# A change to a kernel

A Trainium2 kernel in Tile. Each change is traced through the code before it is run; then its result is given, and at the end why.

## The inputs

From the reference program:

~~~python
D_MODEL = 1024
BATCH = 1
SEQ = 256
DEPTH = 2
N_MIXERS = 4
RMS_EPS = 1e-6
ROPE_THETA = 500000.0
ROPE_FRACTION = 4
A_HEADS = 8
A_HEAD_DIM = D_MODEL // A_HEADS
MOBA_BLOCK = 256
MOBA_TOPK = 3
MOBA_QCHUNK = 16
B_HEADS = 8
B_HEAD_DIM = D_MODEL // (2 * B_HEADS)
B_QBLOCK = 128
SUBLN_EPS = 1e-5
C_WIDTH = D_MODEL
C_BLOCKS = 8
C_BLOCK_DIM = C_WIDTH // C_BLOCKS
C_CONV = 4
LRU_C = 8.0
D_HEADS = 4
D_QK_DIM = D_MODEL // D_HEADS
D_V_DIM = 2 * D_QK_DIM
RET_CHUNK = 128
RET_THETA = 10000.0
GN_EPS = 1e-5
D_FF = 2816
FFN_CONV = 3
kernel_name = "hybrid_moba_diffattn_rglru_retention_trunk"
~~~

The reference program's inputs, by name, type and shape:

~~~text
x: float32 [1, 256, 1024]
norm_mix_g: float32 [2, 1024]
norm_ffn_g: float32 [2, 1024]
norm_final_g: float32 [1024]
a_w_in: float32 [1, 1024, 3072]
a_w_out: float32 [1, 1024, 1024]
b_w_in: float32 [1, 1024, 3072]
b_w_out: float32 [1, 1024, 1024]
b_lam_q1: float32 [1, 64]
b_lam_k1: float32 [1, 64]
b_lam_q2: float32 [1, 64]
b_lam_k2: float32 [1, 64]
b_subln_g: float32 [1, 128]
c_w_in: float32 [0, 1024, 2048]
c_conv_w: float32 [0, 4, 1024]
c_conv_b: float32 [0, 1024]
c_w_a: float32 [0, 8, 128, 128]
c_b_a: float32 [0, 8, 128]
c_w_x: float32 [0, 8, 128, 128]
c_b_x: float32 [0, 8, 128]
c_lambda: float32 [0, 1024]
c_w_out: float32 [0, 1024, 1024]
d_w_in: float32 [0, 1024, 6144]
d_gn_g: float32 [0, 2048]
d_w_out: float32 [0, 2048, 1024]
ffn_w_in: float32 [2, 1024, 5632]
ffn_conv_w: float32 [2, 3, 2816]
ffn_conv_b: float32 [2, 2816]
ffn_w_out: float32 [2, 2816, 1024]
~~~

## The kernel

This version passes the check below.

~~~python
import math
from contextlib import ExitStack
import concourse.bass as bass
import concourse.tile as tile
from concourse import mybir
from concourse._compat import with_exitstack
from concourse.masks import make_identity
F32 = mybir.dt.float32
F32R = mybir.dt.float32r
AF = mybir.ActivationFunctionType
ALU = mybir.AluOpType
PSUM = bass.MemoryType.PSUM
D = 1024
S = 256
NT = S // 128
KT = D // 128
DEPTH = 2
D_FF = 2816
NP = D_FF // 256
RMS_EPS = 1e-6
SUBLN_EPS = 1e-5
LAM_INIT = 0.8 - 0.6 * math.exp(-0.3)
NEG = -1e30
CH = 2048
PER_LAYER = 16 + 3 * NP
ROT = (16, 8)
PRE = 10
@with_exitstack
def tile_trunk(
    ctx: ExitStack,
    tc: tile.TileContext,
    x: bass.AP,
    wts: bass.AP,
    gains: bass.AP,
    conv: bass.AP,
    lams: bass.AP,
    subln: bass.AP,
    rope: bass.AP,
    out: bass.AP,
):
    nc = tc.nc
    const = ctx.enter_context(tc.tile_pool(name="const", bufs=1))
    wpool = ctx.enter_context(tc.tile_pool(name="wpool", bufs=5))
    work = ctx.enter_context(tc.tile_pool(name="work", bufs=2))
    psum = ctx.enter_context(tc.tile_pool(name="psum", bufs=4, space=PSUM))
    ctx.enter_context(tc.manual_schedule())
    def acc():
        return psum.tile([128, 512], F32, name="acc")
    def wk():
        return psum.tile([128, 512], F32, name="wk")
    def arena(shape, dt=F32):
        t = work.tile([128, 1024], F32, name="arena", bufs=10)
        n = 1
        for s in shape:
            n *= s
        t = t[:, :n]
        if dt != F32:
            t = t.bitcast(dt)
        letters = "abcd"[:len(shape)]
        pat = f"p ({' '.join(letters)}) -> p {' '.join(letters)}"
        return t.rearrange(pat, **{c: s for c, s in zip(letters[:-1], shape[:-1])})
    h = [const.tile([128, D], F32, name=f"h{t}") for t in range(NT)]
    for i in range(2):
        nc.sync.dma_start(h[0][:, i * 512:(i + 1) * 512], x[0:128, i * 512:(i + 1) * 512])
    g_tiles = {}
    def load_gain(i):
        row = work.tile([1, D], F32, name="grow", bufs=1)
        nc.sync.dma_start(row, gains[i:i + 1, :])
        g_tiles[i] = work.tile([128, D], F32, name="gain", bufs=2)
        nc.gpsimd.partition_broadcast(g_tiles[i], row)
    cm05 = const.tile([128, 4], F32, name="cm05")
    nc.gpsimd.memset(cm05, -0.5)
    warm = const.tile([128, 4], F32, name="warm")
    nc.scalar.activation(warm, cm05, AF.Exp)
    ident = const.tile([128, 128], F32, name="ident")
    make_identity(nc, ident)
    load_gain(0)
    raws, WH, WL = {}, {}, {}
    n_chunks = DEPTH * PER_LAYER
    state = {"dma": 0, "split": 0}
    def dma_upto(n):
        while state["dma"] <= min(n, n_chunks - 1):
            c = state["dma"]
            r = wpool.tile([128, CH], F32, name="raw", bufs=3)
            if c < 2:
                for i in range(2):
                    nc.sync.dma_start(r[:, i * 1024:(i + 1) * 1024], wts[c, :, i * 1024:(i + 1) * 1024])
                    if c == 0 and i == 0:
                        nc.sync.dma_start(h[1], x[128:256, :])
            else:
                nc.sync.dma_start(r, wts[c])
            raws[c] = r
            state["dma"] += 1
    def split_upto(n):
        while state["split"] < min(n, 2 * n_chunks):
            c, i = divmod(state["split"], 2)
            if i == 0:
                dma_upto(c)
                WH[c] = wpool.tile([128, CH], F32R, name="wh")
                WL[c] = wpool.tile([128, CH], F32R, name="wl")
            s = slice(i * 1024, (i + 1) * 1024)
            r = raws[c][:, s]
            nc.scalar.copy(WH[c][:, s], r)
            nc.vector.tensor_tensor(WL[c][:, s], r, WH[c][:, s].bitcast(F32), op=ALU.subtract)
            state["split"] += 1
            if i == 1:
                raws.pop(c)
                dma_upto(c + 3)
    def pump(c):
        return [(2, lambda: split_upto(2 * c + 1)), (14, lambda: split_upto(2 * c + 2))]
    dma_upto(1)
    mask = const.tile([128, 384], F32, name="mask")
    nc.gpsimd.memset(mask, 0.0)
    for s in (0, 256):
        nc.gpsimd.affine_select(out=mask[:, s:s + 128], in_=mask[:, s:s + 128],
                                compare_op=ALU.is_ge, fill=NEG, base=0,
                                pattern=[[-1, 128]], channel_multiplier=1)
    rope_t = const.tile([128, 192], F32, name="rope")
    nc.sync.dma_start(rope_t, rope)
    conv_t = const.tile([128, DEPTH, 2 * NP, 4], F32, name="conv")
    nc.sync.dma_start(conv_t, conv)
    sub_t = const.tile([128, 1], F32, name="sub")
    nc.sync.dma_start(sub_t, subln)
    lam_t = const.tile([128, 4, 64], F32, name="lamv")
    nc.sync.dma_start(lam_t, bass.AP(tensor=lams.tensor, offset=lams.offset,
                                       ap=[[0, 128], [64, 4], [1, 64]]))
    nlam = const.tile([128, 1], F32, name="nlam")
    gs = const.tile([128, 1], F32, name="gs")
    def lam_setup():
        lp = work.tile([128, 64], F32, name="lp", bufs=1)
        ls = work.tile([128, 2], F32, name="ls", bufs=1)
        for i in range(2):
            nc.vector.tensor_tensor(lp, lam_t[:, 2 * i], lam_t[:, 2 * i + 1], op=ALU.mult)
            nc.vector.reduce_sum(ls[:, i:i + 1], lp, axis=mybir.AxisListType.X)
        le = work.tile([128, 2], F32, name="le", bufs=1)
        nc.scalar.activation(le, ls, AF.Exp)
        nc.vector.scalar_tensor_tensor(nlam, le[:, 1:2], -LAM_INIT, le[:, 0:1],
                                       op0=ALU.add, op1=ALU.subtract)
        nc.vector.tensor_scalar(gs, sub_t, 1.0 - LAM_INIT, None, op0=ALU.mult)
    xh = const.tile([128, NT, KT, 128], F32R, name="xh")
    xl = const.tile([128, NT, KT, 128], F32R, name="xl")
    st = {}
    def stats(t, i):
        if i == 0:
            st[t] = (work.tile([128, D], F32, name="hn"), work.tile([128, 4], F32, name="st"))
        hn, s = st[t]
        c = slice(i * 512, (i + 1) * 512)
        nc.scalar.activation(hn[:, c], h[t][:, c], AF.Square, scale=1.0 / 32.0,
                             accum_out=s[:, i:i + 1])
    def normalise(t, gi):
        hn, s = st[t]
        nc.vector.scalar_tensor_tensor(s[:, 2:3], s[:, 0:1], RMS_EPS, s[:, 1:2],
                                       op0=ALU.add, op1=ALU.add)
        nc.gpsimd.tensor_tensor(s[:, 3:4], s[:, 2:3], cm05[:, 0:1], op=ALU.pow)
        for i in range(2):
            c = slice(i * 512, (i + 1) * 512)
            nc.vector.scalar_tensor_tensor(hn[:, c], h[t][:, c], s[:, 3:4], g_tiles[gi][:, c],
                                           op0=ALU.mult, op1=ALU.mult)
    def norm_t(t, i):
        hn, _ = st[t]
        p = wk()
        for k in range(4):
            nc.tensor.transpose(p[:, k * 128:(k + 1) * 128],
                                hn[:, (4 * i + k) * 128:(4 * i + k + 1) * 128], ident)
        p = p.rearrange("p (k q) -> p k q", k=4)
        ks = slice(4 * i, 4 * i + 4)
        nc.scalar.copy(xh[:, t, ks], p)
        nc.vector.tensor_tensor(xl[:, t, ks], p, xh[:, t, ks].bitcast(F32), op=ALU.subtract)
    def mm(o, l, r, start, stop):
        return lambda: nc.tensor.matmul(o, l, r() if callable(r) else r, start=start, stop=stop)
    def passes(n, lh, ll, rh, rl):
        return ([(k, lh, rh) for k in range(n)] + [(k, lh, rl) for k in range(n)]
                + [(k, ll, rh) for k in range(n)])
    def run(main, smalls=()):
        n = len(main)
        at = {}
        for pos, f in smalls:
            at.setdefault(min(pos, n), []).append(f)
        for i in range(n + 1):
            for f in at.get(i, []):
                f()
            if i < n:
                main[i]()
    def proj(o, c0, t):
        r = []
        for ph in range(3):
            for k in range(KT):
                l = (xh, xh, xl)[ph][:, t, k]
                w = (WH, WL, WH)[ph][c0 + k // 4]
                r.append(mm(o, l, w[:, (k % 4) * 512:(k % 4 + 1) * 512],
                            ph == 0 and k == 0, ph == 2 and k == KT - 1))
        return r
    def proj_part(o, c, k0, t, first, last):
        r = []
        for ph in range(3):
            for k in (k0, k0 + 1):
                l = (xh, xh, xl)[ph][:, t, 4 * (c % 2) + k]
                w = (WH, WL, WH)[ph]
                r.append(mm(o, l, lambda w=w, k=k: w[c][:, k * 512:(k + 1) * 512], first and ph == 0 and k == k0,
                            last and ph == 2 and k == k0 + 1))
        return r
    def mixer(layer, base):
        hd = 128 if layer == 0 else 64
        nh = 512 // hd
        half = ROT[layer]
        scale = hd ** -0.5
        o0 = 0 if layer == 0 else 128
        cc = rope_t[:, o0:o0 + 4 * half].rearrange("p (t i e) -> p t i e", t=2, i=2)
        ss = rope_t[:, o0 + 4 * half:o0 + 8 * half].rearrange("p (t i e) -> p t i e", t=2, i=2)
        fill = {}
        tr = {}
        vs = {}
        pt = {}
        oT = {}
        rot = {}
        def evac_qk(p, kind, hf, t):
            pv = p.rearrange("p (n e) -> p n e", n=nh)
            q = work.tile([128, nh, hd], F32, name="qsb", bufs=3)
            pr = pv[:, :, :2 * half].rearrange("p n (i e) -> p n i e", i=2)
            t1 = work.tile([128, nh, 2, half], F32, name="rp1", bufs=1)
            t2 = work.tile([128, nh, 2, half], F32, name="rp2", bufs=1)
            nc.scalar.copy(q[:, :, 2 * half:], pv[:, :, 2 * half:])
            nc.vector.tensor_tensor(t1, pr, cc[:, t, None].to_broadcast([128, nh, 2, half]), op=ALU.mult)
            for i in range(2):
                nc.vector.tensor_tensor(t2[:, :, i], pr[:, :, 1 - i],
                                        ss[:, t, i, None].to_broadcast([128, nh, half]), op=ALU.mult)
            nc.vector.tensor_tensor(q[:, :, :2 * half].rearrange("p n (i e) -> p n i e", i=2),
                                    t1, t2, op=ALU.add)
            rot[kind, hf, t] = q
        def trans(kind, hf, t):
            q = rot.pop((kind, hf, t)).rearrange("p n e -> p (n e)")
            if t == 0:
                tr[kind, hf] = arena([NT, 4, 128])
            p = wk()
            for k in range(4):
                nc.tensor.transpose(p[:, k * 128:(k + 1) * 128], q[:, k * 128:(k + 1) * 128], ident)
            nc.scalar.copy(tr[kind, hf][:, t], p.rearrange("p (k q) -> p k q", k=4))
        def evac_v(p, hf, t):
            if t == 0:
                vs[hf] = arena([NT, 512])
            nc.scalar.copy(vs[hf][:, t], p)
        maps = 1 if layer == 0 else 2
        probs = {}
        def scores(hh):
            hf, hl = divmod(hh, 4)
            q, k = tr["q", hf], tr["k", hf]
            es = []
            sm = work.tile([128, 4, 2 * maps], F32, name="smx", bufs=3)
            for m in range(maps):
                r = slice(m * hd, (m + 1) * hd) if maps == 2 else slice(0, 128)
                p = wk()
                for b, (tq, tk) in enumerate(((0, 0), (1, 0), (1, 1))):
                    nc.tensor.matmul(p[:, b * 128:(b + 1) * 128], q[r, tq, hl], k[r, tk, hl],
                                     start=True, stop=True)
                s = work.tile([128, 384], F32, name="sc", bufs=4)
                for tq in range(2):
                    c = slice(0, 128) if tq == 0 else slice(128, 384)
                    i = 2 * m + tq
                    nc.vector.tensor_tensor_reduce(s[:, c], p[:, c], mask[:, c], 1.0, NEG,
                                                   op0=ALU.add, op1=ALU.max,
                                                   accum_out=sm[:, 0, i:i + 1])
                es.append(s)
            nc.vector.tensor_scalar(sm[:, 1], sm[:, 0], -scale, None, op0=ALU.mult)
            for m in range(maps):
                for tq in range(2):
                    c = slice(0, 128) if tq == 0 else slice(128, 384)
                    i = 2 * m + tq
                    nc.scalar.activation(es[m][:, c], es[m][:, c], AF.Exp, bias=sm[:, 1, i:i + 1],
                                         scale=scale, accum_out=sm[:, 2, i:i + 1])
            probs[hh] = (es, sm)
        def weigh(hh):
            es, sm = probs[hh]
            nc.vector.reciprocal(sm[:, 3], sm[:, 2])
            if maps == 2:
                nc.vector.tensor_scalar(sm[:, 3, 2:4], sm[:, 3, 2:4], nlam, None, op0=ALU.mult)
            for tq in range(2):
                c = slice(0, 128) if tq == 0 else slice(128, 384)
                if maps == 1:
                    nc.vector.tensor_scalar(es[0][:, c], es[0][:, c], sm[:, 3, tq:tq + 1], None,
                                            op0=ALU.mult)
                else:
                    nc.vector.tensor_scalar(es[1][:, c], es[1][:, c], sm[:, 3, 2 + tq:3 + tq], None,
                                            op0=ALU.mult)
                    nc.vector.scalar_tensor_tensor(es[0][:, c], es[0][:, c], sm[:, 3, tq:tq + 1],
                                                   es[1][:, c], op0=ALU.mult, op1=ALU.add)
        def trans_p(hh):
            es, _ = probs.pop(hh)
            if hh % 2 == 0:
                pt[hh // 2] = arena([2, 384])
            p = wk()
            for b in range(3):
                nc.tensor.transpose(p[:, b * 128:(b + 1) * 128], es[0][:, b * 128:(b + 1) * 128], ident)
            nc.scalar.copy(pt[hh // 2][:, hh % 2], p[:, :384])
        def oT_of(hf):
            if hf not in oT:
                oT[hf] = (arena([NT, 4, 128], F32R), arena([NT, 4, 128], F32R))
            return oT[hf]
        def av_a(pair):
            hf = pair // 2
            v = vs[hf]
            p = wk()
            for j in range(2):
                hl = (2 * pair + j) % 4
                P = pt[pair][:, j]
                vv = [v[:, t, hl * 128:(hl + 1) * 128] for t in range(2)]
                o = p[:, j * 256:(j + 1) * 256]
                nc.tensor.matmul(o[:, 0:128], vv[0], P[:, 0:128], start=True, stop=True)
                nc.tensor.matmul(o[:, 128:256], vv[0], P[:, 128:256], start=True, stop=False)
                nc.tensor.matmul(o[:, 128:256], vv[1], P[:, 256:384], start=False, stop=True)
            oh, ol = oT_of(hf)
            k = (2 * pair) % 4
            pv = p.rearrange("p (j t q) -> p t j q", j=2, t=2)
            nc.scalar.copy(oh[:, :, k:k + 2], pv)
            nc.vector.tensor_tensor(ol[:, :, k:k + 2], pv, oh[:, :, k:k + 2].bitcast(F32),
                                    op=ALU.subtract)
        on = {}
        def av_b(hf, t):
            v = vs[hf]
            p = wk()
            for hl in range(4):
                P = pt[2 * hf + hl // 2][:, hl % 2]
                vv = [v[:, i, hl * 128:(hl + 1) * 128] for i in range(2)]
                o = p[:, hl * 128:(hl + 1) * 128]
                if t == 0:
                    nc.tensor.matmul(o, P[:, 0:128], vv[0], start=True, stop=True)
                else:
                    nc.tensor.matmul(o, P[:, 128:256], vv[0], start=True, stop=False)
                    nc.tensor.matmul(o, P[:, 256:384], vv[1], start=False, stop=True)
            o = work.tile([128, 4, 128], F32, name="qsb", bufs=3)
            s = work.tile([128, 3, 4], F32, name="sub")
            nc.scalar.activation(o.rearrange("p n e -> p (n e)"), p, AF.Square, scale=128 ** -0.5)
            nc.vector.reduce_sum(s[:, 0], o, axis=mybir.AxisListType.X)
            nc.vector.tensor_scalar(s[:, 1], s[:, 0], SUBLN_EPS, None, op0=ALU.add)
            nc.gpsimd.tensor_tensor(s[:, 2], s[:, 1], cm05, op=ALU.pow)
            nc.vector.tensor_tensor(o, p.rearrange("p (n e) -> p n e", n=4),
                                    s[:, 2, :, None].to_broadcast([128, 4, 128]), op=ALU.mult)
            on[hf, t] = o
        def trans_o(hf, t):
            o = on.pop((hf, t))
            oh, ol = oT_of(hf)
            p = wk()
            for k in range(4):
                nc.tensor.transpose(p[:, k * 128:(k + 1) * 128], o[:, k], ident)
            pv = p.rearrange("p (k q) -> p k q", k=4)
            nc.scalar.activation(oh[:, t], pv, AF.Copy, scale=gs)
            nc.vector.scalar_tensor_tensor(ol[:, t], pv, gs, oh[:, t].bitcast(F32),
                                           op0=ALU.mult, op1=ALU.subtract)
        def ev(time, f, *a):
            sl = int(time)
            fill.setdefault(sl, []).append((int((time - sl) * 24), lambda: f(*a)))
        for i, kind in enumerate("qk"):
            for hf in range(2):
                for t in range(2):
                    ev(4 * hf + 2 * i + t + 1.7, trans, kind, hf, t)
        starts = ((5.05, 5.55, 6.05, 6.55, 9.05, 9.5, 10.0, 10.5) if layer == 0 else
                  (5.05, 6.0, 7.0, 8.0, 9.05, 9.7, 10.4, 11.05))
        for hh, s in enumerate(starts):
            ev(s, scores, hh)
            ev(s + 0.46, weigh, hh)
            ev(s + 0.92, trans_p, hh)
        if layer == 0:
            for i, s in enumerate((10.6, 11.0, 12.3, 12.6)):
                ev(s, av_a, i)
        else:
            for t in range(2):
                ev(10.35 + 0.3 * t, av_b, 0, t)
                ev(11.25 + 0.3 * t, trans_o, 0, t)
                ev(12.35 + 0.3 * t, av_b, 1, t)
                ev(13.25 + 0.3 * t, trans_o, 1, t)
        order = [("q", 0), ("k", 0), ("q", 1), ("k", 1), ("v", 0), ("v", 1)]
        slot = 0
        def evac(p, kind, hf, t):
            return lambda: evac_v(p, hf, t) if kind == "v" else evac_qk(p, kind, hf, t)
        if layer == 0:
            ps = [acc(), acc()]
            main = []
            for c in range(2):
                for t in range(2):
                    for k in (0, 2):
                        main += proj_part(ps[t], c, k, t, c == 0 and k == 0, c == 1 and k == 2)
            sm = [(12, lambda: norm_t(1, 0)), (12, lambda: norm_t(1, 1)),
                  (12, lambda: split_upto(4)), (18, lambda: split_upto(5)),
                  (24, lambda: split_upto(6)), (30, lambda: split_upto(7)),
                  (36, evac(ps[0], "q", 0, 0)), (37, lambda: split_upto(8)), (44, lambda: split_upto(9))]
            sm += [(p + 24, f) for p, f in fill.get(1, [])]
            run(main, sm)
            load_gain(1)
            fill.setdefault(2, []).insert(0, (0, evac(ps[1], "q", 0, 1)))
            fill[2].append((12, lam_setup))
        for i, (kind, hf) in enumerate(order):
            for t in range(2):
                if layer or slot > 1:
                    if slot == 0:
                        sm = [(17, lambda: norm_t(1, 0)), (21, lambda: norm_t(1, 1))]
                    else:
                        sm = fill.get(slot, [])
                    p = acc()
                    run(proj(p, base + 2 * i, t), pump(base + 2 * i + 3 + t) + sm)
                    if slot == 0:
                        load_gain(2 * layer + 1)
                    fill.setdefault(slot + 1, []).insert(0, (0, evac(p, kind, hf, t)))
                slot += 1
        b = base + 12
        po = {}
        def part(hf, t, n, lo):
            oh, ol = oT[lo]
            c = b + 2 * lo + n
            r = []
            for ph in range(3):
                for k in range(4):
                    r.append(mm(po[t, n], (oh, oh, ol)[ph][:, t, k],
                                (WH, WL, WH)[ph][c][:, k * 512:(k + 1) * 512],
                                lo == 0 and ph == 0 and k == 0, lo == 1 and ph == 2 and k == 3))
            return r
        for n in range(2):
            for t in range(2):
                po[t, n] = acc()
            run(part(0, 0, n, 0) + part(0, 1, n, 0), fill.get(slot, []) + pump(b + n + 4))
            slot += 1
        split_upto(2 * (b + 6) + 2)
        tail(lambda t: part(1, t, 0, 1), lambda t: part(1, t, 1, 1), po, 2 * layer + 1)
    def tail(m0, m1, po, gi):
        run(m0(0) + m1(0), [(12, lambda: add_h(0, 0, po[0, 0]))])
        add_h(0, 1, po[0, 1])
        normalise(0, gi)
        run(m0(1) + m1(1), [(12, lambda: add_h(1, 0, po[1, 0]))]
            + ([(16, lambda: norm_t(0, 0)), (20, lambda: norm_t(0, 1))] if gi < 2 * DEPTH else []))
        add_h(1, 1, po[1, 1])
        normalise(1, gi)
    def add_h(t, n, p):
        c = slice(n * 512, (n + 1) * 512)
        nc.vector.tensor_tensor(h[t][:, c], p, h[t][:, c], op=ALU.add)
        stats(t, n)
    def ffn(layer, base):
        gi = 2 * layer + 1
        def chunk(j, what):
            return base + 3 * j + (0, 1, 2)[what]
        G = {}
        def first_pair(t):
            p = acc()
            r = []
            for u in range(2):
                for ph in range(3):
                    for k in range(KT):
                        r.append(mm(p[:, u * 256:(u + 1) * 256], (xh, xh, xl)[ph][:, t, k],
                                    (WH, WL, WH)[ph][chunk_of[0, u]][:, k * 256:(k + 1) * 256],
                                    ph == 0 and k == 0, ph == 2 and k == KT - 1))
            return p, r
        def form_b(j, u):
            p = wk()
            c = chunk_of[j, u]
            r = []
            for b in range(2):
                for ph in range(3):
                    for k in range(KT):
                        w = (WH, WL, WH)[ph][c].rearrange("p (k b f) -> p k b f", k=KT, b=2)
                        r.append(mm(p[:, b * 256:(b + 1) * 256], w[:, k, b],
                                    (xh, xh, xl)[ph][:, :, k],
                                    ph == 0 and k == 0, ph == 2 and k == KT - 1))
            return p, r
        def post_gate(j, p):
            y = work.tile([128, 2, 256], F32, name="qsb", bufs=3)
            for b in range(2):
                cw = conv_t[:, layer, 2 * j + b]
                pb = p[:, b * 256:(b + 1) * 256]
                nc.scalar.activation(y[:, b], pb, AF.Identity, bias=cw[:, 3:4], scale=cw[:, 2:3])
                for s in (1, 2):
                    nc.vector.scalar_tensor_tensor(y[:, b, s:], pb[:, :256 - s], cw[:, 2 - s:3 - s],
                                                   y[:, b, s:], op0=ALU.mult, op1=ALU.add)
            nc.scalar.activation(y, y, AF.Silu)
            G[j] = y
        def post_up(j, p):
            y = G[j]
            nc.vector.tensor_tensor(y, y, p.rearrange("p (b q) -> p b q", b=2), op=ALU.mult)
            g = arena([2, 2, 256], F32R)
            nc.scalar.copy(g[:, 0], y)
            nc.vector.tensor_tensor(g[:, 1], y, g[:, 0].bitcast(F32), op=ALU.subtract)
            G[j] = g
        po = {}
        def outp(j, t, n):
            g = G[j]
            c = chunk_of[j, 2]
            r = []
            for ph in range(3):
                for k in range(2):
                    r.append(mm(po[t, n], g[:, (0, 0, 1)[ph], k, t * 128:(t + 1) * 128],
                                (WH, WL, WH)[ph][c][:, k * 1024 + n * 512:k * 1024 + (n + 1) * 512],
                                j == 0 and ph == 0 and k == 0, j == NP - 1 and ph == 2 and k == 1))
            return r
        seq = ffn_order()
        chunk_of = {key: base + i for i, key in enumerate(seq)}
        tok = {}
        tok[0], r = first_pair(0)
        run(r, [(36, lambda: norm_t(1, 0)), (41, lambda: norm_t(1, 1))])
        split_upto(2 * (base + 4) + 2)
        load_gain(gi + 1)
        pg = wk()
        pu = wk()
        def turn(t):
            for u, p in enumerate((pg, pu)):
                for b in range(2):
                    nc.tensor.transpose(p[:, b * 256 + t * 128:b * 256 + (t + 1) * 128],
                                        ts[t][:, u * 256 + b * 128:u * 256 + (b + 1) * 128], ident)
        ts = {}
        def evac_tok(t):
            ts[t] = work.tile([128, 512], F32, name="qsb", bufs=3)
            nc.scalar.copy(ts[t], tok[t])
        evac_tok(0)
        tok[1], r = first_pair(1)
        run(r, [(24, lambda: turn(0))])
        evac_tok(1)
        split_upto(2 * (base + 5) + 2)
        p, r = form_b(1, 0)
        def both():
            turn(1)
            post_gate(0, pg)
            post_up(0, pu)
        run(r, [(16, both)])
        post_gate(1, p)
        split_upto(2 * (base + 6) + 2)
        p, r = form_b(1, 1)
        run(r)
        post_up(1, p)
        for t in range(2):
            for n in range(2):
                po[t, n] = acc()
        for j in range(2, NP):
            for u in range(2):
                split_upto(2 * (chunk_of[j, u] + 3) + 2)
                p, r = form_b(j, u)
                run(r)
                (post_gate if u == 0 else post_up)(j, p)
                if u == 0:
                    split_upto(2 * (chunk_of[j, u] + 4) + 2)
                    r = []
                    for t in range(2):
                        for n in range(2):
                            r += outp(j - 2, t, n)
                    run(r)
        split_upto(2 * (base + len(seq) + 2) + 2)
        tail(lambda t: outp(NP - 2, t, 0) + outp(NP - 1, t, 0),
             lambda t: outp(NP - 2, t, 1) + outp(NP - 1, t, 1), po, gi + 1)
    def finish():
        for t in range(NT):
            for i in range(2):
                c = slice(i * 512, (i + 1) * 512)
                nc.sync.dma_start(out[t * 128:(t + 1) * 128, c], st[t][0][:, c])
    w = wk()
    for i in range(PRE):
        nc.tensor.transpose(w[:, :128], ident, ident)
    stats(0, 0)
    stats(0, 1)
    normalise(0, 0)
    split_upto(1)
    norm_t(0, 0)
    norm_t(0, 1)
    stats(1, 0)
    stats(1, 1)
    normalise(1, 0)
    split_upto(2)
    for layer in range(DEPTH):
        base = layer * PER_LAYER
        mixer(layer, base)
        ffn(layer, base + 16)
    finish()
def ffn_order():
    seq = [(0, 0), (0, 1), (1, 0), (1, 1)]
    for j in range(2, NP):
        seq += [(j, 0), (j - 2, 2), (j, 1)]
    seq += [(NP - 2, 2), (NP - 1, 2)]
    return seq
def kernel(**inputs):
    import numpy as np
    import concourse.bacc as _bacc
    import concourse.tile as _tile
    from concourse.bass_utils import run_bass_kernel_spmd as _run
    a = {n: np.ascontiguousarray(np.asarray(v)) for n, v in inputs.items()}
    f = np.float32
    chunks = []
    def rows(w):
        return w.reshape(-1, 128, w.shape[1]).transpose(1, 0, 2)
    for layer, m in enumerate("ab"):
        w = a[f"{m}_w_in"][0]
        for part, hf in ((0, 0), (1, 0), (0, 1), (1, 1), (2, 0), (2, 1)):
            c = rows(w[:, part * D + hf * 512:part * D + (hf + 1) * 512])
            chunks += [c[:, 0:4], c[:, 4:8]]
        w = a[f"{m}_w_out"][0]
        for k in range(2):
            for n in range(2):
                chunks.append(rows(w[k * 512:(k + 1) * 512, n * 512:(n + 1) * 512]))
        wi, wo = a["ffn_w_in"][layer], a["ffn_w_out"][layer]
        for j, u in ffn_order():
            s = slice(j * 256, (j + 1) * 256)
            if u == 2:
                chunks.append(rows(wo[s]))
            else:
                chunks.append(rows(wi[:, u * D_FF:(u + 1) * D_FF][:, s]))
    wts = np.stack([c.reshape(128, CH) for c in chunks])
    gains = np.stack([a["norm_mix_g"][0], a["norm_ffn_g"][0], a["norm_mix_g"][1], a["norm_ffn_g"][1],
                      a["norm_final_g"]])
    conv = np.concatenate([a["ffn_conv_w"], a["ffn_conv_b"][:, None]], axis=1)
    conv = np.ascontiguousarray(conv.reshape(DEPTH, 4, 2 * NP, 128).transpose(3, 0, 2, 1))
    lams = np.stack([a[f"b_lam_{n}"][0] for n in ("q1", "k1", "q2", "k2")])
    subln = np.ascontiguousarray(a["b_subln_g"][0][:, None])
    tables = []
    for half in ROT:
        inv = f(500000.0) ** (-np.arange(0, 2 * half, 2, dtype=f) / f(2 * half))
        ang = np.arange(S, dtype=f)[:, None] * inv.astype(f)[None, :]
        cos = np.cos(ang.astype(np.float64)).astype(f)
        sin = np.sin(ang.astype(np.float64)).astype(f)
        for pair in ((cos, cos), (-sin, sin)):
            t = np.stack(pair, axis=1).reshape(NT, 128, 2 * half).transpose(1, 0, 2)
            tables.append(t.reshape(128, -1))
    rope = np.ascontiguousarray(np.concatenate(tables, axis=1))
    arrays = {"x": a["x"][0], "wts": wts, "gains": gains, "conv": conv, "lams": lams,
              "subln": subln, "rope": rope}
    nc = _bacc.Bacc("TRN2", target_bir_lowering=False, num_devices=1)
    feed, args = {}, []
    for name, v in arrays.items():
        v = np.ascontiguousarray(v)
        feed[f"in_{name}_dram"] = v
        args.append(nc.dram_tensor(f"in_{name}_dram", v.shape, mybir.dt.from_np(v.dtype),
                                   kind="ExternalInput").ap())
    args.append(nc.dram_tensor("out_0_dram", (S, D), F32, kind="ExternalOutput").ap())
    with _tile.TileContext(nc) as tc:
        tile_trunk(tc, *args)
    r = _run(nc, [feed], core_ids=[0])
    return np.asarray(r.results[0]["out_0_dram"]).reshape(1, S, D)
~~~

## The check

Each version is built for the chip and then run in the instruction-level simulator with its race detector on. The run must end, and the outputs must be finite and agree with the reference within bounds. A version can fail by a data race, a semaphore race, a deadlock, NaN or inf, wrong values, a read of memory that it has not written, or a refusal by the build. The simulator fills memory that was never written with NaN and refuses most reads of bytes that still belong to an earlier tile. Tile gives a tile its slot at its first write; tiles of one tag take their slots in the order in which the code first writes them, while other ready work may be reordered; a deadlock over slots is found when the kernel is built.

## Change 1, to the kernel above

~~~diff
--- before.py
+++ after.py
@@ -24,7 +24,7 @@
 CH = 2048
 PER_LAYER = 16 + 3 * NP
 ROT = (16, 8)
-PRE = 10
+PRE = 22
 @with_exitstack
 def tile_trunk(
     ctx: ExitStack,
@@ -60,11 +60,12 @@
         pat = f"p ({' '.join(letters)}) -> p {' '.join(letters)}"
         return t.rearrange(pat, **{c: s for c, s in zip(letters[:-1], shape[:-1])})
     h = [const.tile([128, D], F32, name=f"h{t}") for t in range(NT)]
-    for i in range(2):
-        nc.sync.dma_start(h[0][:, i * 512:(i + 1) * 512], x[0:128, i * 512:(i + 1) * 512])
     g_tiles = {}
+    def load_x(t, i):
+        c = slice(i * 512, (i + 1) * 512)
+        nc.sync.dma_start(h[t][:, c], x[t * 128:(t + 1) * 128, c])
     def load_gain(i):
-        row = work.tile([1, D], F32, name="grow", bufs=1)
+        row = work.tile([128, D], F32, name="junk", bufs=1)[0:1]
         nc.sync.dma_start(row, gains[i:i + 1, :])
         g_tiles[i] = work.tile([128, D], F32, name="gain", bufs=2)
         nc.gpsimd.partition_broadcast(g_tiles[i], row)
@@ -75,6 +76,7 @@
     ident = const.tile([128, 128], F32, name="ident")
     make_identity(nc, ident)
     load_gain(0)
+    load_x(0, 0)
     raws, WH, WL = {}, {}, {}
     n_chunks = DEPTH * PER_LAYER
     state = {"dma": 0, "split": 0}
@@ -82,11 +84,15 @@
         while state["dma"] <= min(n, n_chunks - 1):
             c = state["dma"]
             r = wpool.tile([128, CH], F32, name="raw", bufs=3)
-            if c < 2:
+            if c == 0:
+                for i in range(4):
+                    nc.sync.dma_start(r[:, i * 512:(i + 1) * 512], wts[c, :, i * 512:(i + 1) * 512])
+                    if i == 1:
+                        load_x(1, 0)
+            elif c == 1:
                 for i in range(2):
+                    load_x(i, 1)
                     nc.sync.dma_start(r[:, i * 1024:(i + 1) * 1024], wts[c, :, i * 1024:(i + 1) * 1024])
-                    if c == 0 and i == 0:
-                        nc.sync.dma_start(h[1], x[128:256, :])
             else:
                 nc.sync.dma_start(r, wts[c])
             raws[c] = r
@@ -98,10 +104,12 @@
                 dma_upto(c)
                 WH[c] = wpool.tile([128, CH], F32R, name="wh")
                 WL[c] = wpool.tile([128, CH], F32R, name="wl")
-            s = slice(i * 1024, (i + 1) * 1024)
-            r = raws[c][:, s]
-            nc.scalar.copy(WH[c][:, s], r)
-            nc.vector.tensor_tensor(WL[c][:, s], r, WH[c][:, s].bitcast(F32), op=ALU.subtract)
+            n = 512 if c == 0 else 1024
+            for s in range(i * 1024, (i + 1) * 1024, n):
+                s = slice(s, s + n)
+                r = raws[c][:, s]
+                nc.scalar.copy(WH[c][:, s], r)
+                nc.vector.tensor_tensor(WL[c][:, s], r, WH[c][:, s].bitcast(F32), op=ALU.subtract)
             state["split"] += 1
             if i == 1:
                 raws.pop(c)
@@ -140,22 +148,27 @@
     xh = const.tile([128, NT, KT, 128], F32R, name="xh")
     xl = const.tile([128, NT, KT, 128], F32R, name="xl")
     st = {}
+    def cols(i):
+        return slice(i * 512, (i + 1) * 512)
+    def start_norm(t):
+        st[t] = (work.tile([128, D], F32, name="hn"), work.tile([128, 4], F32, name="st"))
     def stats(t, i):
-        if i == 0:
-            st[t] = (work.tile([128, D], F32, name="hn"), work.tile([128, 4], F32, name="st"))
-        hn, s = st[t]
-        c = slice(i * 512, (i + 1) * 512)
-        nc.scalar.activation(hn[:, c], h[t][:, c], AF.Square, scale=1.0 / 32.0,
-                             accum_out=s[:, i:i + 1])
-    def normalise(t, gi):
-        hn, s = st[t]
+        junk = work.tile([128, D], F32, name="junk", bufs=1)[:, cols(i)]
+        nc.scalar.activation(junk, h[t][:, cols(i)], AF.Square, scale=1.0 / 32.0,
+                             accum_out=st[t][1][:, i:i + 1])
+    def rstd(t):
+        s = st[t][1]
         nc.vector.scalar_tensor_tensor(s[:, 2:3], s[:, 0:1], RMS_EPS, s[:, 1:2],
                                        op0=ALU.add, op1=ALU.add)
         nc.gpsimd.tensor_tensor(s[:, 3:4], s[:, 2:3], cm05[:, 0:1], op=ALU.pow)
+    def times_gain(t, i, gi):
+        nc.vector.tensor_tensor(st[t][0][:, cols(i)], h[t][:, cols(i)], g_tiles[gi][:, cols(i)],
+                                op=ALU.mult)
+    def normalise(t, gi):
+        rstd(t)
         for i in range(2):
-            c = slice(i * 512, (i + 1) * 512)
-            nc.vector.scalar_tensor_tensor(hn[:, c], h[t][:, c], s[:, 3:4], g_tiles[gi][:, c],
-                                           op0=ALU.mult, op1=ALU.mult)
+            nc.vector.scalar_tensor_tensor(st[t][0][:, cols(i)], h[t][:, cols(i)], st[t][1][:, 3:4],
+                                           g_tiles[gi][:, cols(i)], op0=ALU.mult, op1=ALU.mult)
     def norm_t(t, i):
         hn, _ = st[t]
         p = wk()
@@ -205,8 +218,8 @@
         half = ROT[layer]
         scale = hd ** -0.5
         o0 = 0 if layer == 0 else 128
-        cc = rope_t[:, o0:o0 + 4 * half].rearrange("p (t i e) -> p t i e", t=2, i=2)
-        ss = rope_t[:, o0 + 4 * half:o0 + 8 * half].rearrange("p (t i e) -> p t i e", t=2, i=2)
+        cc = rope_t[:, o0:o0 + 4 * half].rearrange("p (t e) -> p t e", t=2)
+        ss = rope_t[:, o0 + 4 * half:o0 + 8 * half].rearrange("p (t e) -> p t e", t=2)
         fill = {}
         tr = {}
         vs = {}
@@ -214,18 +227,21 @@
         oT = {}
         rot = {}
         def evac_qk(p, kind, hf, t):
+            r = st[t][1][:, 3:4]
             pv = p.rearrange("p (n e) -> p n e", n=nh)
             q = work.tile([128, nh, hd], F32, name="qsb", bufs=3)
-            pr = pv[:, :, :2 * half].rearrange("p n (i e) -> p n i e", i=2)
-            t1 = work.tile([128, nh, 2, half], F32, name="rp1", bufs=1)
-            t2 = work.tile([128, nh, 2, half], F32, name="rp2", bufs=1)
-            nc.scalar.copy(q[:, :, 2 * half:], pv[:, :, 2 * half:])
-            nc.vector.tensor_tensor(t1, pr, cc[:, t, None].to_broadcast([128, nh, 2, half]), op=ALU.mult)
+            t1 = work.tile([128, nh, 2 * half], F32, name="rp1", bufs=1)
+            t2 = work.tile([128, nh, 2 * half], F32, name="rp2", bufs=1)
+            nc.vector.scalar_tensor_tensor(t1, pv[:, :, :2 * half], r,
+                                           cc[:, t, None].to_broadcast([128, nh, 2 * half]),
+                                           op0=ALU.mult, op1=ALU.mult)
             for i in range(2):
-                nc.vector.tensor_tensor(t2[:, :, i], pr[:, :, 1 - i],
-                                        ss[:, t, i, None].to_broadcast([128, nh, half]), op=ALU.mult)
-            nc.vector.tensor_tensor(q[:, :, :2 * half].rearrange("p n (i e) -> p n i e", i=2),
-                                    t1, t2, op=ALU.add)
+                a, b = slice(i * half, (i + 1) * half), slice((1 - i) * half, (2 - i) * half)
+                nc.vector.scalar_tensor_tensor(t2[:, :, a], pv[:, :, b], r,
+                                               ss[:, t, None, a].to_broadcast([128, nh, half]),
+                                               op0=ALU.mult, op1=ALU.mult)
+            nc.vector.tensor_tensor(q[:, :, :2 * half], t1, t2, op=ALU.add)
+            nc.scalar.activation(q[:, :, 2 * half:], pv[:, :, 2 * half:], AF.Copy, scale=r)
             rot[kind, hf, t] = q
         def trans(kind, hf, t):
             q = rot.pop((kind, hf, t)).rearrange("p n e -> p (n e)")
@@ -238,7 +254,7 @@
         def evac_v(p, hf, t):
             if t == 0:
                 vs[hf] = arena([NT, 512])
-            nc.scalar.copy(vs[hf][:, t], p)
+            nc.scalar.activation(vs[hf][:, t], p, AF.Copy, scale=st[t][1][:, 3:4])
         maps = 1 if layer == 0 else 2
         probs = {}
         def scores(hh):
@@ -374,15 +390,20 @@
         if layer == 0:
             ps = [acc(), acc()]
             main = []
-            for c in range(2):
-                for t in range(2):
-                    for k in (0, 2):
-                        main += proj_part(ps[t], c, k, t, c == 0 and k == 0, c == 1 and k == 2)
-            sm = [(12, lambda: norm_t(1, 0)), (12, lambda: norm_t(1, 1)),
-                  (12, lambda: split_upto(4)), (18, lambda: split_upto(5)),
-                  (24, lambda: split_upto(6)), (30, lambda: split_upto(7)),
-                  (36, evac(ps[0], "q", 0, 0)), (37, lambda: split_upto(8)), (44, lambda: split_upto(9))]
-            sm += [(p + 24, f) for p, f in fill.get(1, [])]
+            for c, k, t in ((0, 0, 0), (0, 2, 0), (0, 0, 1), (0, 2, 1),
+                            (1, 0, 0), (1, 0, 1), (1, 2, 0), (1, 2, 1)):
+                main += proj_part(ps[t], c, k, t, c == 0 and k == 0, c == 1 and k == 2)
+            sm = [(2, lambda: times_gain(1, 0, 0)), (5, lambda: split_upto(2)),
+                  (11, lambda: norm_t(1, 0)),
+                  (12, lambda: times_gain(0, 1, 0)), (14, lambda: norm_t(0, 1)),
+                  (15, lambda: times_gain(1, 1, 0)), (15, lambda: split_upto(3)),
+                  (24, lambda: norm_t(1, 1)), (25, lambda: split_upto(4))]
+            for t in range(2):
+                sm += [(26, lambda t=t: stats(t, 0)), (26, lambda t=t: stats(t, 1)),
+                       (26, lambda t=t: rstd(t))]
+            sm += [(30, lambda: split_upto(5)), (32, lambda: split_upto(6)), (40, lambda: split_upto(7)),
+                   (42, evac(ps[0], "q", 0, 0)), (43, lambda: split_upto(8)), (47, lambda: split_upto(9))]
+            fill.setdefault(2, []).extend((2, f) for p, f in fill.get(1, []))
             run(main, sm)
             load_gain(1)
             fill.setdefault(2, []).insert(0, (0, evac(ps[1], "q", 0, 1)))
@@ -391,7 +412,7 @@
             for t in range(2):
                 if layer or slot > 1:
                     if slot == 0:
-                        sm = [(17, lambda: norm_t(1, 0)), (21, lambda: norm_t(1, 1))]
+                        sm = [(8, lambda: norm_t(1, 0)), (14, lambda: norm_t(1, 1))]
                     else:
                         sm = fill.get(slot, [])
                     p = acc()
@@ -420,17 +441,27 @@
         split_upto(2 * (b + 6) + 2)
         tail(lambda t: part(1, t, 0, 1), lambda t: part(1, t, 1, 1), po, 2 * layer + 1)
     def tail(m0, m1, po, gi):
-        run(m0(0) + m1(0), [(12, lambda: add_h(0, 0, po[0, 0]))])
-        add_h(0, 1, po[0, 1])
-        normalise(0, gi)
-        run(m0(1) + m1(1), [(12, lambda: add_h(1, 0, po[1, 0]))]
-            + ([(16, lambda: norm_t(0, 0)), (20, lambda: norm_t(0, 1))] if gi < 2 * DEPTH else []))
-        add_h(1, 1, po[1, 1])
-        normalise(1, gi)
-    def add_h(t, n, p):
-        c = slice(n * 512, (n + 1) * 512)
-        nc.vector.tensor_tensor(h[t][:, c], p, h[t][:, c], op=ALU.add)
-        stats(t, n)
+        mix = gi == 2
+        last = gi == 2 * DEPTH
+        def add_h(t, n):
+            if n == 0:
+                start_norm(t)
+            c = cols(n)
+            nc.vector.tensor_tensor(h[t][:, c], po[t, n], h[t][:, c], op=ALU.add)
+            stats(t, n)
+            if mix:
+                times_gain(t, n, gi)
+            if n == 1:
+                rstd(t) if mix else normalise(t, gi)
+        run(m0(0) + m1(0), [(12, lambda: add_h(0, 0))])
+        add_h(0, 1)
+        sm = [(12, lambda: add_h(1, 0))]
+        if mix:
+            sm += [(4, lambda: norm_t(0, 0)), (10, lambda: norm_t(0, 1))]
+        elif not last:
+            sm += [(16, lambda: norm_t(0, 0)), (20, lambda: norm_t(0, 1))]
+        run(m0(1) + m1(1), sm)
+        add_h(1, 1)
     def ffn(layer, base):
         gi = 2 * layer + 1
         def chunk(j, what):
@@ -548,16 +579,11 @@
     w = wk()
     for i in range(PRE):
         nc.tensor.transpose(w[:, :128], ident, ident)
-    stats(0, 0)
-    stats(0, 1)
-    normalise(0, 0)
+    for t in range(2):
+        start_norm(t)
+    times_gain(0, 0, 0)
+    norm_t(0, 0)
     split_upto(1)
-    norm_t(0, 0)
-    norm_t(0, 1)
-    stats(1, 0)
-    stats(1, 1)
-    normalise(1, 0)
-    split_upto(2)
     for layer in range(DEPTH):
         base = layer * PER_LAYER
         mixer(layer, base)
~~~

### Trace

1. The diff, in order.
   - `PRE` goes from 10 to 22: more transposes into `w`, one `wk` bank.
   - The `h` loads become `load_x(t, i)` and are interleaved with chunks 0 and 1.
   - `grow` becomes partition 0 of a `junk` tile (bufs=1).
   - `split_upto` gets an inner loop over pieces of `n` columns.
   - `stats` writes its squares to `junk`; `start_norm`, `rstd` and `times_gain` are new.
   - `evac_qk` and `evac_v` multiply by `st[t][1][:, 3:4]`, and the rope views become 3-D.
   - The layer 0 opening run gets a new order and new positions; `fill[1]` moves to `fill[2]`.
   - `tail` gets `mix` and `last`; the prologue shrinks.

2. Who writes `h` before it is read? `load_x(0, 0)` follows `load_gain(0)`. Chunk 0 issues `load_x(1, 0)` at `i == 1`, and chunk 1 issues `load_x(0, 1)` and `load_x(1, 1)`. All four halves are written once, through `dma_upto(1)`, before any reader. Chunk 0 arrives in four 512-column pieces covering 2048. Closed.

3. `junk`: `[128, D]` fp32 costs 4096 bytes per partition, as `[1, D]` did. Could one slot knot? The row of `load_gain(0)` is read by `partition_broadcast`, emitted before any `stats`. The row of `load_gain(1)` follows the `stats` calls at position 26. Each holder's accesses precede the next holder's first write in code order, so the tag makes no cycle.

4. `split_upto`, run by hand. The header is `def split_upto(n):` with `while state["split"] < min(n, 2 * n_chunks):`. The body now holds `n = 512 if c == 0 else 1024`. Is this `n` a separate name? It is not: it is the parameter, and the loop condition evaluates it again after each trip.
   - `PER_LAYER` = 16 + 3·11 = 49, so `n_chunks` = 98 and `2 * n_chunks` = 196.
   - The first call is `split_upto(1)` in the prologue. Trip 1: 0 < min(1, 196), c = 0, i = 0, then `n` = 512; pieces 0:512 and 512:1024 are split and the state becomes 1.
   - Condition again: 1 < min(512, 196) holds. Trip 2 splits chunk 0's second half, pops its raw tile and calls `dma_upto(3)`.
   - Trip 3: c = 1, `n` = 1024, and the condition is 2 < 196.
   - Middle trip: state 10 gives c = 5, i = 0, and allocates `WH[5]` and `WL[5]`.
   - Last trip: state 195 gives c = 97, i = 1; the state becomes 196 and the loop ends.

   One call therefore emits the splits of all 98 chunks, ahead of the first projection matmul.

5. Does Python stop on this? `raws[c]` exists for every c, because `dma_upto(c)` runs at i == 0 and `dma_upto(c + 3)` is capped at `n_chunks - 1`. Later calls find 196 < min(n, 196) false and do nothing. The lazy `w[c]` finds its key. Tracing reaches the end.

6. Do the raw slots knot first? `raw` has three. Chunk 3's DMA takes chunk 0's slot, whose only readers are the copies and subtracts of trips 1 and 2, already emitted. That tag moves freely as long as the splits do.

7. The `wh` and `wl` slots: `wpool` has bufs=5 and these tiles take no override. Chunks 0 to 4 fill them. `WH[5]` is first written by `nc.scalar.copy(WH[c][:, s], r)` and needs the slot of `WH[0]`. That slot is free only after every reader of `WH[0]`, the `proj_part` matmuls for c = 0 with t = 0 and t = 1 among them.
   - The t = 1 matmuls start at `main[12]` and read `xh[:, 1, 0:4]`.
   - Its writer is `nc.scalar.copy(xh[:, t, ks], p)` in `norm_t(1, 0)`, emitted at position 11, after all 196 splits.
   - The kernel is under `tc.manual_schedule()`, and the Trainium skill's PSUM page states that ScalarE queues are strict FIFO. The ScalarE copy into `WH[5]` stands ahead of the copy into `xh`.

   So `WH[5]` waits for matmuls that wait for a ScalarE copy queued behind it.

8. Could reordering of other ready work open the cycle? If the `xh` copy could move forward, `WH[0]` might be released. However, `wh` tiles must be first written in code order, and 93 further chunks still wait. Later slots depend on readers deep in the kernel, which need ScalarE and VectorE evacuations emitted after the splits. With code order held, the cycle at chunk 5 is certain.

9. Opening run, as intended. The sequence has 48 matmuls: chunk 0 t0 at 0–11, t1 at 12–23, chunk 1 from 24. `norm_t(1, 0)` at 11, `norm_t(0, 1)` at 14 and `norm_t(1, 1)` at 24 precede readers at 12, 24 and 30. `rstd` at 26 precedes the evacuation at 42, and t0's group ends at 41. First and last flags fall once per bank. Closed.

10. Rope and scaling. The host rows for one t hold 2·half contiguous values, so `p (t e)` is right; `t2[..., a]` pairs `pv[..., b]` with `ss[..., a]`, where -sin comes first. Each new vector op has one PSUM tensor. The per-token factor commutes with the projection and is restored in both evacuations.

11. `tail`: for gi = 2, `times_gain` and `rstd` run, and `norm_t(0, 0)` at 4 and `norm_t(0, 1)` at 10 follow both gains. For gi = 1, 3 and 4, `normalise` still fills `hn`. The old `st` tiles are last read at slot 12, before `start_norm`. No fault here.

12. Forecast: data placement and arithmetic hold up. The reused name `n` turns `split_upto(1)` into a split of all 98 chunks against five slots. The sixth `wh` tile waits for readers that depend on later ScalarE work, on every schedule that keeps code order. A cycle over slots is found when the kernel is built, before any value or race is examined.

Verdict before the run: it deadlocks (chance of passing: 3 in 100).

### Result

The version deadlocked.

~~~text
DeadlockException: Deadlock detected!
Tile wh_197 (needed by I-199, InstTensorCopy from kernel.py::111) is waiting for a slot of tag 'wh' (without tag= or offset=, a tile's tag is its name) of pool 'wpool' (bufs=5); all of that tag's slots are held by wh_151, wh_165, wh_173, wh_181, wh_189.
Tile raw_203 (needed by I-204, InstDMACopy from kernel.py::97) is waiting for a slot of tag 'raw' (without tag= or offset=, a tile's tag is its name) of pool 'wpool' (bufs=3); all of that tag's slots are held by raw_179, raw_187, raw_195.
If the tiles on a line above must be live at the same time, raise bufs= for their tag or give some of them another tag.
  line 651, in kernel: with _tile.TileContext(nc) as tc:
~~~

## Trying a fix

Steps 4 and 7 found it: wh_197 at I-199 is the ScalarE copy for chunk 5, and wh_151 to wh_189 are chunks 0 to 4. Raw_203 follows from the stalled splits. The piece width needs its own name, leaving the parameter `n` as the loop's bound.

~~~diff
--- before.py
+++ after.py
@@ -105,7 +105,7 @@
                 WH[c] = wpool.tile([128, CH], F32R, name="wh")
                 WL[c] = wpool.tile([128, CH], F32R, name="wl")
-            n = 512 if c == 0 else 1024
-            for s in range(i * 1024, (i + 1) * 1024, n):
-                s = slice(s, s + n)
+            width = 512 if c == 0 else 1024
+            for s in range(i * 1024, (i + 1) * 1024, width):
+                s = slice(s, s + width)
                 r = raws[c][:, s]
                 nc.scalar.copy(WH[c][:, s], r)
~~~

With `n` intact, `split_upto(1)` makes one trip and `split_upto(9)` reaches only chunk 4, so five `wh` slots suffice until chunk 0's matmuls are emitted. Chunk 0's second half is split at position 5, before its reader at 6; chunk 1's halves at 15 and 25 precede readers at 24 and 36. No space is added. The remaining risk is a fault in the new load order or the per-token scaling that the deadlock hid. Chance of passing: 88 in 100.

The patched version passed the check.

The run confirms that a separate width name removes the slot deadlock, and no second fault showed in this check; the patched version was not run on a chip. The patch cures the fault: each `split_upto` call stops at its own bound. It keeps the smaller pieces for chunk 0 and the rest of the change, gives up no overlap, and adds no order. No other place needs the same mend.

## Why change 1 failed

The deciding rule comes from Python and from the pool: an assignment to a parameter changes the bound that the `while` line reads on its next trip, and a tag's next tile needs a slot whose readers can finish. Before the change, the body of `split_upto` never assigned `n`, so each call stopped where its caller asked and the projection matmuls were emitted between the splits.

On a chip. The build stops while the instructions are being ordered, so no program exists and nothing reaches a chip.

The trace in hindsight. Step 4 decided it, by running the loop and seeing that `n` is the parameter; step 7 carried it to the sixth `wh` tile, and the message confirms that. The pass of the patched version bears out step 4, since renaming the width was enough. Step 5 holds, as the exception arises at the TileContext line. The raw tag stalled too, consistent with the condition in step 6, "as long as the splits do". The patched version keeps the opening order, rope and tail code that steps 9 to 11 examined, and its run found no fault there.

To carry over. When a change adds an assignment inside a `while` loop, check whether the loop condition reads that name again, be it a parameter or another variable, and count the trips with the new value against the slots of each tag the body allocates.
